# A change to a kernel

A Trainium2 kernel in Tile. Each change is traced through the code before it is run; then its result is given, and at the end why.

## The inputs

From the reference program:

~~~python
D_MODEL = 2048
BATCH = 1
SEQ = 512
DEPTH = 1
DEC_BATCH = 8
DEC_SEQ = 8
PAST_LEN = 512
PAGE_SIZE = 128
RET_HEADS = 4
RET_DK = 256
RET_DV = 256
RET_WIDTH = RET_HEADS * RET_DV
RET_CHUNK = 128
NSA_HEADS = 16
NSA_KV = 4
NSA_REP = NSA_HEADS // NSA_KV
HEAD_DIM = 64
NSA_WIDTH = NSA_HEADS * HEAD_DIM
CMP_LEN = 32
CMP_STRIDE = 16
CMP_HIDDEN = 256
SEL_BLK = 64
SEL_TOPK = 16
WINDOW = 512
WIN_QBLK = 128
SEL_QBLK = 32
SCALE = HEAD_DIM ** -0.5
D_MIX = RET_WIDTH + NSA_WIDTH
SPLITS = (RET_HEADS * RET_DK, RET_HEADS * RET_DK, RET_WIDTH, RET_WIDTH, NSA_WIDTH, 6 * NSA_KV * HEAD_DIM, 3 * NSA_HEADS)
D_IN = sum(SPLITS)
D_FF = 5632
CONV_W = 3
EPS = 1e-6
kernel_name = 'retnet_nsa_hymba_convffn_step'
_drawn_inputs = setup_inputs
def setup_inputs(seed: int = 0) -> dict:
    key = jax.random.key(seed)
    ks = iter(jax.random.split(key, 32))
    def nrm(shape, scale):
        return jax.random.normal(next(ks), shape, jnp.float32) * scale
    n_pages = PAST_LEN // PAGE_SIZE
    n_used = DEC_BATCH * n_pages
    n_pool = n_used + max(1, n_used // 4)
    win_buf = min(WINDOW, PAST_LEN)
    L = DEPTH
    return {
        'x_prompt': nrm((BATCH, SEQ, D_MODEL), 1.0),
        'x_sample': nrm((DEC_BATCH, DEC_SEQ, D_MODEL), 1.0),
        'cache_kv': nrm((L, n_pool, PAGE_SIZE, 4, NSA_KV, HEAD_DIM), 1.0),
        'cache_win': nrm((L, DEC_BATCH, win_buf, 2, NSA_KV, HEAD_DIM), 1.0),
        'state_ret': nrm((L, DEC_BATCH, RET_HEADS, RET_DK, RET_DV), 0.5),
        'state_conv': nrm((L, DEC_BATCH, CONV_W - 1, 2 * D_FF), 1.0),
        'page_table': jax.random.permutation(next(ks), n_pool)[:n_used].reshape(DEC_BATCH, n_pages).astype(jnp.int32),
        'g_attn': 1.0 + nrm((L, D_MODEL), 0.1),
        'w_in': nrm((L, D_MODEL, D_IN), D_MODEL ** -0.5),
        'q_norm': 1.0 + nrm((L, HEAD_DIM), 0.1),
        'k_norm_cmp': 1.0 + nrm((L, HEAD_DIM), 0.1),
        'k_norm_slc': 1.0 + nrm((L, HEAD_DIM), 0.1),
        'k_norm_win': 1.0 + nrm((L, HEAD_DIM), 0.1),
        'cmp_pe': nrm((L, 2, CMP_LEN, HEAD_DIM), 0.5),
        'cmp_w1': nrm((L, 2, CMP_LEN, HEAD_DIM, CMP_HIDDEN), (CMP_LEN * HEAD_DIM) ** -0.5),
        'cmp_b1': nrm((L, 2, CMP_HIDDEN), 0.01),
        'cmp_w2': nrm((L, 2, CMP_HIDDEN, HEAD_DIM), CMP_HIDDEN ** -0.5),
        'cmp_b2': nrm((L, 2, HEAD_DIM), 0.01),
        'ret_gn': 1.0 + nrm((L, RET_HEADS, RET_DV), 0.1),
        'w_out': nrm((L, D_MIX, D_MODEL), D_MIX ** -0.5),
        'g_ffn': 1.0 + nrm((L, D_MODEL), 0.1),
        'w_up': nrm((L, D_MODEL, 2 * D_FF), D_MODEL ** -0.5),
        'conv_w': nrm((L, CONV_W, 2 * D_FF), CONV_W ** -0.5),
        'conv_b': nrm((L, 2 * D_FF), 0.01),
        'w_down': nrm((L, D_FF, D_MODEL), D_FF ** -0.5),
    }
def setup_inputs(seed=0):
    import zlib
    import numpy as np
    out = dict(_drawn_inputs(seed))
    spreads = {}
    factors = {'q_norm': 3.494, 'k_norm_cmp': 8.0, 'cmp_b1': 8.0, 'cmp_b2': 8.0, 'conv_b': 8.0}
    for name, (base, spread) in spreads.items():
        noise = np.random.default_rng([zlib.crc32(name.encode()), seed]).standard_normal(out[name].shape)
        drawn = base * np.exp(spread * noise) if base else spread * noise
        out[name] = __import__('jax').numpy.asarray(drawn.astype(out[name].dtype))
    for name, factor in factors.items():
        out[name] = (out[name] * factor).astype(out[name].dtype)
    return out
~~~

## The kernel

This version passes the check below. Parts that the changes do not touch are left out, as marked.

~~~python
from collections import deque
from contextlib import ExitStack
import numpy as np
import concourse.bass as bass
from concourse import mybir
from concourse.bass import ds
F32 = mybir.dt.float32
F32R = mybir.dt.float32r
I32 = mybir.dt.int32
AF = mybir.ActivationFunctionType
ALU = mybir.AluOpType
AX = mybir.AxisListType
PSUM = bass.MemoryType.PSUM
DRAM = bass.MemoryType.DRAM
NT = 576
NP = 512
HB = 288
D_FF = 5632
EPS = 1e-6
FW = 594
WAIT, NOW = object(), object()
# ... lines 22 to 25 left out
class Stream:
    def __init__(self, k, raw_bufs, ahead):
        self.k = k
        self.raws = {}
        self.raw_order = []
        self.raw_tiles = {}
        self.chunks = []
        self.loaded = 0
        self.prepped = self.split = 0
        self.late = None
        self.used = 0
        self.raw_bufs = raw_bufs
        self.ahead = ahead
        self.parts = {}
        self.last_use = {}
    def add(self, key, ap, shape, sub):
        if key not in self.raws:
            self.raws[key] = (ap, shape)
            self.raw_order.append(key)
# ... lines 45 to 51 stand in the diff
        self.k.nc.sync.dma_start(out=t, in_=ap)
        self.raw_tiles[key] = t
        self.loaded += 1
# ... lines 55 to 61 stand in the diff
        lo = self.k.wpool.tile([128, 4, w], F32R, name="wlo", tag="wlo", bufs=self.ahead)
        self.k.nc.scalar.activation(hi, src, AF.Copy)
        self._lo()
        self.late = (hi, lo, src)
        self.parts[self.prepped] = (hi, lo)
        self.prepped += 1
    def _lo(self):
        if self.late:
            hi, lo, src = self.late
            self.k.nc.vector.tensor_tensor(lo, src, hi.bitcast(F32), ALU.subtract)
            self.late = None
# ... lines 73 to 82 stand in the diff
        if j >= self.split:
            self._lo()
        return self.parts.pop(j)
    def prep_to(self, n):
        while self.prepped < min(len(self.chunks), n):
            self._prep()
class Clock:
    def __init__(self):
        self.at = {"pe": 0.0, "dve": 0.0, "act": 0.0, "pool": 0.0, "sync": 0.0}
        self.written, self.read = {}, {}
        self.last = 0.0
    def issue(self, eng, outs, ins, cost, dma=0.0):
# ... lines 95 to 101 left out
        self.at[eng] = t + cost
# ... lines 103 to 111 left out
class Engine:
    def __init__(self, eng, clock, name, cost):
        self._eng, self._clock, self._name, self._cost = eng, clock, name, cost
    def __getattr__(self, f):
# ... lines 116 to 119 left out
        def call(*a, **kw):
            dma = f == "dma_start"
            c = 0.0 if dma else self._cost(f, a, kw)
            outs = [kw["out"] if "out" in kw else a[0]] + [kw[n] for n in ("accum_out",) if n in kw]
# ... lines 124 to 164 left out
        self.gen, self.time, self.last, self.eng, self.done = gen, time, last, "pe", False
class Kern:
# ... lines 167 to 171 left out
        self.threads = []
        self.flags = set()
        self.free = {}
        self.slots = {}
        self.held = set()
    def spawn(self, gen, now=False, first=False):
        k = self.clock
        th = Thread(gen, k.last + 180, k.last)
        self.threads.insert(0, th) if first else self.threads.append(th)
        if now:
            self.step(th)
        return th
    def join(self, *ths):
        while not all(t.done for t in ths):
            yield WAIT
    def step(self, th):
        k = self.clock
        while True:
# ... lines 190 to 214 left out
            else:
                t = k.ready(d) if d != 0 else th.last
# ... lines 217 to 222 left out
    def pump(self):
        k = self.clock.at
        for _ in range(6):
            if max(k["dve"], k["act"]) - k["pe"] > self.backlog:
                return
            for th in list(self.threads):
                if self.runs(th) and self.step(th):
                    break
# ... lines 231 to 244 stand in the diff
            return True
        return False
    def give(self, what):
        self.free[what] += 1
    def act(self, out, in_, func=AF.Copy, **kw):
        return self.nc.scalar.activation(out, in_, func, **kw)
    def sub(self, out, a, b):
        return self.nc.vector.tensor_tensor(out, a, b, ALU.subtract)
    def split(self, hi, lo, src):
        self.act(hi, src)
        self.sub(lo, src, hi.bitcast(F32))
    def split_ps(self, hi, lo, src, p):
        self.held.add(p.tensor.name)
        return self.spawn(self._split(hi, lo, src, p), first=True)
    def split_sb(self, hi, lo, src):
        return self.spawn(self._split(hi, lo, src), first=True)
    def _split(self, hi, lo, src, p=None):
# ... lines 262 to 273 left out
    def tr(self, out, in_):
        k = in_.shape[0]
        self.nc.tensor.transpose(out, in_, self.ident[:k, :k])
    def z(self, name="z"):
        return self.zpool.tile([128, NT], F32, name=name, tag="z")
    def ps(self, tag, shape=(128, 512)):
        t = self.psum.tile(list(shape), F32, name=tag, tag=tag, bufs=PSB[tag])
        self.slots.setdefault(tag, deque(maxlen=PSB[tag])).append(t.tensor.name)
        return t
# ... lines 283 to 289 left out
    def want(self, tag, shape=(128, 512), hold=False):
        yield tag
        while self.slot_free(tag) + 180 > self.clock.at["pe"]:
            yield tag
        t = self.ps(tag, shape)
        if hold:
            self.held.add(t.tensor.name)
        return t
    def done(self, t):
        self.held.discard(t.tensor.name)
    def zp(self):
        free = self.slot_free("zp")
        t = self.ps("zp", (128, 1024))
        self.clock.read[t.tensor.name] = free
        return t
    @staticmethod
    def halves(ps):
        return ps.rearrange("p (a b) -> p a b", a=2)[:, :, :HB]
    @staticmethod
    def h2(t):
# ... lines 310 to 324 stand in the diff
                    last = q == nq - 1 and i == 3
                    for n, (w, x) in enumerate(((hi, ahi), (lo, ahi), (hi, alo))):
                        for h in range(2):
                            self.mm(o[:M, 512 * h:512 * h + HB], w[:, i, :M], x[:, HB * h:HB * h + HB],
                                    first and n == 0, last and n == 2)
                        if n < 2:
                            self.pump()
# ... lines 332 to 338 stand in the diff
        ids = []
        for h in range(len(kts) // 8):
            r = kts[8 * h] * 128
            ap = w[r:r + 1024, c0:c0 + M].rearrange("(k p) c -> p k c", p=128)
            for s in range(2):
                ids.append(self.st.add((key, c0, h), ap, (8, M), lambda t, s=s: t[:, 4 * s:4 * s + 4, :]))
        return ids
    def add_pair(self, w, kts, c0, c1, key):
        ids = ([], [])
        for h in range(len(kts) // 8):
            r = kts[8 * h] * 128
            for s in range(2):
                for n, c in enumerate((c0, c1)):
# ... lines 352 to 373 stand in the diff
        nc.vector.memset(self.half, 0.0)
        for h in range(2):
# ... lines 376 to 437 stand in the diff
        if scale is None:
            self.nc.vector.tensor_tensor(self.h2(z[:M]), self.halves(ps)[:M], r, ALU.mult)
        else:
            self.nc.vector.scalar_tensor_tensor(self.h2(z[:M]), self.halves(ps)[:M], scale, r,
                                                op0=ALU.mult, op1=ALU.mult)
        return z
    def gates_done(self, ps):
        nc = self.nc
# ... lines 446 to 448 left out
        self.gsc = self.dram("gsc", (48, 64))
        nc.gpsimd.dma_start(out=self.gsc, in_=z[:48, NP:NT])
        self.gt = self.ppool.tile([128, 4, 48], F32, name="gt")
        yield "pe", z
        p = yield from self.want("fa", hold=True)
# ... lines 454 to 458 left out
    def norms(self, sq, w, sel, n):
# ... lines 460 to 487 left out
        outs = []
# ... lines 489 to 515 left out
    def kv_done(self, kind, gp, ps):
# ... lines 517 to 570 left out
    def add_post(self, gen):
        self.spawn(gen, now=True, first=True)
    def compress(self):
        nc, a = self.nc, self.a
        kv = a["cache_kv"][0].rearrange("n (p t) k g d -> n p t k (g d)", t=2)
        with ExitStack() as es:
# ... lines 577 to 600 left out
            for c in range(2):
# ... lines 602 to 604 left out
                for q in range(5):
                    if q < 4:
                        raws.append(pool.tile([128, 4, 256], F32, name="w1r", tag="pc", bufs=2))
# ... lines 608 to 613 left out
                for ch in range(3):
# ... lines 615 to 622 left out
                    ths = []
                    for s in range(3):
# ... lines 625 to 631 left out
                        for gp in range(2):
# ... lines 633 to 641 left out
                            else:
                                xr = self.z("xr")
# ... lines 644 to 715 left out
    def put_mix(self, kt, c0, src, w):
        hi, lo = self.zr("mh"), self.zr("ml")
# ... lines 718 to 756 left out
    def att_group(self, pool, st, g, dc, blk):
# ... lines 758 to 760 left out
        def load(kind, n):
            ld = pool.tile([128, 512], F32, name="ld", tag="ld", bufs=2)
            if kind == "v":
                nc.sync.dma_start(out=ld[:, :256].rearrange("p (a b) -> p a b", a=4),
                                  in_=self.vs[n, gp].rearrange("p (a b) -> p a b", a=4)[:, :, hs])
            elif kind == "q":
                for s in range(2):
                    nc.sync.dma_start(out=ld[64 * s:64 * s + 64],
                                      in_=self.qs[2 * g + n // 2][64 * (n % 2):64 * (n % 2) + 64])
            else:
                for s in range(2):
                    nc.sync.dma_start(out=ld[64 * s:64 * s + 64], in_=self.ks[n, gp][hs])
            return ld
# ... lines 774 to 891 left out
        ths = []
# ... lines 893 to 906 left out
        self.spawn(self.att_values(pool, st, g, r, half, spans, P, m, ths), first=True)
# ... lines 908 to 922 left out
        self.act(m, m, scale=-1.0)
# ... lines 924 to 969 left out
            st["mix"] = pool.tile([128, 512], F32, name="mx", tag="mx", bufs=2)
# ... lines 971 to 989 left out
            pool = es.enter_context(self.tc.tile_pool(name="dec", bufs=1, side="right"))
            st = {}
            bias = pool.tile([128, 552 + 520], F32, name="bias")
# ... lines 993 to 1045 left out
    def dec_scores(self, pool, st, b, bias, qf, kn, gd, md):
# ... lines 1047 to 1053 left out
        for br in range(2):
# ... lines 1055 to 1058 left out
            ths = [thq]
# ... lines 1060 to 1088 left out
        self.spawn(self.dec_values(pool, st, b, P, m, late, mr, gd, md), first=True)
    def dec_bias(self, P, p, bias, m, br, hf, w):
# ... lines 1091 to 1093 left out
        add = lambda c0, c1, col: self.nc.vector.tensor_tensor_reduce(
# ... lines 1095 to 1100 left out
    def dec_values(self, pool, st, b, P, m, late, mr, gd, md):
# ... lines 1102 to 1126 left out
        ths = [self.split_ps(pm[0], pm[1], p[:48, :128], p)]
# ... lines 1128 to 1130 left out
        for br in range(2):
# ... lines 1132 to 1135 left out
            c0 = (0, 560)[br]
# ... lines 1137 to 1169 left out
    def ret_done(self, kind, h, half, ps):
        nc = self.nc
        z = self.ev(ps, scale=0.0625 if kind == "k" else None)
        key = (kind, h)
        if half == 0:
            self.rd[key] = self.dram(f"r{kind}{h}", (128, 2 * NT))
        d = self.rd[key]
        if kind in "qk":
            if half == 0:
                self.rx1 = z
                return
            x1 = self.rx1
            yield 0
            t1, t2 = self.z("t1"), self.z("t2")
            tt = nc.vector.tensor_tensor
            tt(t1, x1, self.cos, ALU.mult)
            tt(t2, z, self.sin, ALU.mult)
            tt(t1, t1, t2, ALU.subtract)
            gt = nc.gpsimd.tensor_tensor
            gt(x1, x1, self.sin, ALU.mult)
            gt(z, z, self.cos, ALU.mult)
            gt(z, z, x1, ALU.add)
            nc.gpsimd.dma_start(out=d[:, :NT], in_=t1)
            nc.gpsimd.dma_start(out=d[:, NT:], in_=z)
        else:
            if kind == "g":
                self.act(z, z, AF.Silu)
            nc.gpsimd.dma_start(out=d[:, NT * half:NT * half + NT], in_=z)
        if half == 1:
            self.flags.add(f"r{kind}{h}")
        yield 0
# ... lines 1201 to 1222 left out
    def ret_head(self, pool, h, zeta, bm, xi, dmk, qx):
# ... lines 1224 to 1242 left out
        ths = [self.split_sb(k[0], k[1], kf)]
# ... lines 1244 to 1252 left out
        sm, ths = [], []
        yield "pe", q[1], k[1]
        for j in range(4):
# ... lines 1256 to 1260 left out
            sm.append([pool.tile([128, n], F32R, name=f"s{i}", tag=f"s{i}{j}") for i in range(2)])
# ... lines 1262 to 1312 left out
        of = pool.tile([128, 2, NT], F32, name="of", tag="ld", bufs=3)
# ... lines 1314 to 1362 left out
    def ret_gate(self, pool, h, of):
        while f"rg{h}" not in self.flags:
            yield WAIT
        rg = pool.tile([128, 2, NT], F32, name="rg", tag="ld", bufs=3)
# ... lines 1367 to 1390 left out
    def ret_samples(self, pool, h, S, load_state, kd, sd, vd, bm, qx, of, ths):
# ... lines 1392 to 1422 left out
        ss = pool.tile([64, 1], F32, name="ss", tag="ss")
# ... lines 1424 to 1426 left out
        self.act(ss, ss, AF.Sqrt, scale=1.0 / 256, bias=self.eps[:64])
        yield "dve", ss
        nc.vector.reciprocal(ss, ss)
        nc.vector.tensor_scalar(t, t, ss, None, op0=ALU.mult)
        yield "pe", t
        p = yield from self.want("fa", hold=True)
        for e in range(2):
            self.tr(p[:, 64 * e:64 * e + 64], t[:, 128 * e:128 * e + 128])
        yield "act", p
        self.act(of[:, :, NP:NT], p[:, :128].rearrange("p (e i) -> p e i", e=2))
        self.done(p)
        self.give("samples")
    def ret_state(self, h, b, S, p, load_state):
        sn = self.z("sn")[:, :512]
        yield "dve", p
        self.nc.vector.scalar_tensor_tensor(sn, S[b].rearrange("p a b -> p (a b)"), GAM[h] ** 8, p,
                                            op0=ALU.mult, op1=ALU.add)
        self.done(p)
        self.nc.gpsimd.dma_start(out=self.a["ret_sample"][0, b, h].rearrange("(k p) e -> p k e", p=128),
# ... lines 1446 to 1457 stand in the diff
        nc.vector.tensor_tensor(self.h2(h), self.halves(ps), self.h2(x), ALU.add)
        sq = self.z("sq")
        self.act(sq, h, AF.Square)
        if ot == 0:
# ... lines 1462 to 1470 stand in the diff
        self.acts[kt] = (hi, lo)
    def second_norm(self):
        r = yield from self.norms([self.ssq], NT, self.ones, 2048)
        self.nc.vector.tensor_copy(self.rstd[:, :NP], r[0])
        self.nc.vector.tensor_copy(self.rstd[:, NP:NT], r[1][:, 64:128])
        self.done(r[0])
        self.done(r[1])
    def ffn_consts(self):
        nc, a = self.nc, self.a
        pool = self.fpool
        self.cw = pool.tile([128, 4, 88], F32, name="cw")
# ... lines 1482 to 1491 left out
        src = a["state_conv"][0].rearrange("b r (f p) -> f (b r) p", p=128)
# ... lines 1493 to 1501 left out
        self.U = [[pool.tile([128, FW], F32, name=f"u{i}{s}") for s in range(2)] for i in range(2)]
        for i in range(2):
            for s in range(2):
                nc.gpsimd.memset(self.U[i][s][:, 0:2], 0.0)
        yield 0
    def conv(self, f, s, ps):
        nc = self.nc
        c = 44 * s + f
        U = self.U[f % 2][s]
        r = self.rstd
        tt = nc.vector.tensor_tensor
        d = U[:, NP + 2:FW].rearrange("p (b i) -> p b i", i=10)
        tt(U[:, 2:2 + HB], ps[:, :HB], r[:, :HB], ALU.mult)
        tt(U[:, 2 + HB:2 + NP], ps[:, 512:512 + NP - HB], r[:, HB:NP], ALU.mult)
        tt(d[:, :, 2:10], ps[:, 512 + NP - HB:512 + HB].rearrange("p (b t) -> p b t", b=8),
           r[:, NP:NT].rearrange("p (b t) -> p b t", b=8), ALU.mult)
        nc.gpsimd.tensor_copy(d[:, :, 0:2], self.prev[:, c].rearrange("p (b r) -> p b r", b=8))
        if f % 7 == 0:
# ... lines 1520 to 1555 stand in the diff
        nc.vector.tensor_tensor(h, self.halves(ps), h, ALU.add)
        if last:
            self.spawn(self.store_y(ot))
    def store_y(self, ot):
        nc, a = self.nc, self.a
        h = self.hT[:, ot]
        yt = self.fpool.tile([128, 4, 128], F32, name="yt", tag="yt", bufs=2)
        yd = self.fpool.tile([64, 128], F32, name="yd", tag="yd", bufs=2)
        p = yield from self.want("fa")
        for t in range(4):
            self.tr(p[:, 128 * t:128 * t + 128], h[:, 128 * t:128 * t + 128])
        self.act(yt, p.rearrange("p (a b) -> p a b", a=4))
        yield 0
        p = yield from self.want("f2")
        self.tr(p[:64, :128], h[:, NP:NT])
# ... lines 1571 to 1575 left out
    def run(self):
        tc, nc, a = self.tc, self.nc, self.a
        with ExitStack() as es:
# ... lines 1579 to 1586 left out
            self.acts = [None] * 16
            self.st = Stream(self, 2, 4)
            w_in, w_out, w_up, w_down = a["w_in"][0], a["w_out"][0], a["w_up"][0], a["w_down"][0]
            K16 = list(range(16))
            plan = []
            for kind in ("k_cmp", "v_cmp"):
                for gp in range(2):
                    plan.append(("kv", kind, gp, 5120 + 256 * KIND[kind] + 128 * gp))
            plan.append(("gates", None, None, 6656))
            for gp in range(2):
                for kind in ("k_slc", "k_win", "v_slc", "v_win"):
                    plan.append(("kv", kind, gp, 5120 + 256 * KIND[kind] + 128 * gp))
                for i in range(4):
                    plan.append(("q", 4 * gp + i, None, 4096 + 512 * gp + 128 * i))
            for h in range(4):
                for kind, c0 in (("q", 0), ("k", 1024), ("v", 2048)):
# ... lines 1603 to 1632 stand in the diff
            self.kdec = pp.tile([128, 2, 2, 64], F32, name="kdec")
            self.kcd = [pp.tile([128, 2, 8, 32], F32R, name=f"kcd{i}") for i in range(2)]
            self.kcp = pp.tile([128, 4, 32], F32, name="kcp")
            self.vcp = pp.tile([128, 4, 64], F32, name="vcp")
# ... lines 1637 to 1648 stand in the diff
                    self.add_post(self.gates_done(ps))
                elif p[0] == "q":
# ... lines 1651 to 1714 stand in the diff
        for ot in range(16):
            acts = [self.gs[4 * c + i] for i in range(4)]
            ps, = self.gemm([([downs[c][ot]], 128, [0, 1, 2, 3], acts)])
            self.down_done(ot, ps, c == 10)
        for i in range(4):
            self.gs.pop(4 * c + i)
    def add_down(self, w, c):
        ids = []
        for o2 in range(8):
            ap = w[512 * c:512 * c + 512, 256 * o2:256 * o2 + 256].rearrange("(k p) c -> p k c", p=128)
            for s in range(2):
                ids.append(self.st.add(("down", c, o2), ap, (4, 256), lambda t, s=s: t[:, :, 128 * s:128 * s + 128]))
        return ids
def constants():
    f = np.float32
    c = {"c_ident": np.eye(128, dtype=f)}
# ... lines 1731 to 1759 left out
    same = (i[:, None] // 8 == i[None] // 8) & (i[None] >= i[:, None])
# ... lines 1761 to 1781 left out
    for name, shape in _OUTS:
# ... lines 1783 to 1787 left out
~~~

## The check

Each version is built for the chip and then run in the instruction-level simulator with its race detector on. The run must end, and the outputs must be finite and agree with the reference within bounds. A version can fail by a data race, a semaphore race, a deadlock, NaN or inf, wrong values, a read of memory that it has not written, or a refusal by the build. The simulator fills memory that was never written with NaN and refuses most reads of bytes that still belong to an earlier tile. Tile gives a tile its slot at its first write; tiles of one tag take their slots in the order in which the code first writes them, while other ready work may be reordered; a deadlock over slots is found when the kernel is built. The race detector takes semaphore waits and drains, with what follows from them, as order. Queue order serves between TensorE's matmuls and transposes, except in the row-tile case below; on another engine it does not order a compute instruction's write after an earlier compute instruction's read, whatever the distance. It also counts as data races, when nothing orders them, two engines on one PSUM bank and 32-partition quadrant, reads included; two matmuls from different row tiles of one tiling mode into one bank and quadrant; and two Pool instructions in which different Q7 cores both read or both write the same 16 partitions, the cores being counted from each operand's start partition. A wait on an engine's compute instruction covers its earlier compute instructions. Most reads of SBUF or PSUM bytes last written under another tensor's name are refused, padding included.

## Change 1, to the kernel above

~~~diff
--- before.py
+++ after.py
@@ -45,7 +45,7 @@
         self.chunks.append((key, sub))
         self.last_use[key] = len(self.chunks) - 1
         return len(self.chunks) - 1
-    def _load(self):
+    def load(self):
         key = self.raw_order[self.loaded]
         ap, shape = self.raws[key]
         t = self.k.wpool.tile([128] + list(shape), F32, name="raw", tag="raw", bufs=self.raw_bufs)
@@ -55,7 +55,7 @@
     def _prep(self):
         key, sub = self.chunks[self.prepped]
         while key not in self.raw_tiles:
-            self._load()
+            self.load()
         src = sub(self.raw_tiles[key])
         w = src.shape[-1]
         hi = self.k.wpool.tile([128, 4, w], F32R, name="whi", tag="whi", bufs=self.ahead)
@@ -73,10 +73,7 @@
             self.split += 1
         done = sum(1 for q in self.raw_order[:self.loaded] if self.last_use[q] < self.split)
         while self.loaded < len(self.raw_order) and self.loaded - done < self.raw_bufs:
-            self._load()
-    def start(self):
-        while self.loaded < min(self.raw_bufs, len(self.raw_order)):
-            self._load()
+            self.load()
     def get(self, j):
         if j >= self.prepped:
             self.prep_to(j + 1)
@@ -231,14 +228,16 @@
             else:
                 return
     backlog = 5000.0
-    def drain(self):
+    def until(self, ok):
         idle = 0
-        while self.threads:
+        while not ok():
             th = min(self.threads, key=lambda t: t.time)
             self.clock.at["pe"] = max(self.clock.at["pe"], th.time)
             idle = 0 if self.step(th) else idle + 1
             if idle > 2000 * (len(self.threads) + 1):
                 raise RuntimeError("threads wait for what never comes")
+    def drain(self):
+        self.until(lambda: not self.threads)
     def take(self, what):
         if self.free[what] > 0:
             self.free[what] -= 1
@@ -310,15 +309,16 @@
         return t.rearrange("p (a b) -> p a b", a=2)
     def dram(self, name, shape):
         return self.dpool.tile(list(shape), F32, name=name)
-    def gemm(self, tiles, on_kt=None):
+    def gemm(self, tiles, on_kt=None, before=None, ahead=None):
         outs = [self.zp() for _ in tiles]
         nq = len(tiles[0][0])
         for q in range(nq):
             parts = [self.st.get(t[0][q]) for t in tiles]
             for i in range(4):
+                if before:
+                    before(tiles[0][2][4 * q + i])
                 for t, o, (hi, lo) in zip(tiles, outs, parts):
-                    kts = t[2]
-                    kt = kts[4 * q + i]
+                    kt = t[2][4 * q + i]
                     ahi, alo = self.acts[kt] if t[3] is None else t[3][kt]
                     M = t[1]
                     first = q == 0 and i == 0
@@ -332,7 +332,7 @@
                 if on_kt:
                     on_kt(tiles[0][2][4 * q + i])
                 if i == 3:
-                    self.st.prep_to(max(t[0][q] for t in tiles) + 1 + self.st.ahead)
+                    self.st.prep_to(max(t[0][q] for t in tiles) + 1 + (ahead or self.st.ahead))
                 self.pump()
         return outs
     def add_tile(self, w, kts, c0, M, key):
@@ -352,22 +352,26 @@
                     ap = w[r:r + 1024, c:c + 128].rearrange("(k p) c -> p k c", p=128)
                     ids[n].append(self.st.add((key, c, h), ap, (8, 128), lambda t, s=s: t[:, 4 * s:4 * s + 4, :]))
         return ids
-    def consts(self):
+    def consts(self, xp):
         nc, a, cp = self.nc, self.a, self.cpool
         self.ident = cp.tile([128, 128], F32, name="ident")
-        nc.scalar.dma_start(out=self.ident, in_=a["c_ident"])
-        rows = self.z("rows")[:82, :128]
+        nc.sync.dma_start(out=self.ident, in_=a["c_ident"])
         v = lambda n, p: a[n].rearrange("l (r c) -> (l r) c", c=p)
-        nc.scalar.dma_start(out=rows[0:16], in_=v("g_attn", 128))
-        nc.scalar.dma_start(out=rows[16:32], in_=v("g_ffn", 128))
-        nc.scalar.dma_start(out=rows[32:40], in_=a["ret_gn"].rearrange("l h (r c) -> (l h r) c", c=128))
-        nc.scalar.dma_start(out=rows[40:44], in_=a["cmp_b1"].rearrange("l c (r p) -> (l c r) p", p=128))
+        ga = xp.tile([16, 128], F32, name="ga")
+        nc.scalar.dma_start(out=ga, in_=v("g_attn", 128))
+        rows = self.rows = xp.tile([66, 128], F32, name="rows")
+        load = nc.gpsimd.dma_start
+        load(out=rows[0:16], in_=v("g_ffn", 128))
+        load(out=rows[16:24], in_=a["ret_gn"].rearrange("l h (r c) -> (l h r) c", c=128))
+        load(out=rows[24:28], in_=a["cmp_b1"].rearrange("l c (r p) -> (l c r) p", p=128))
         for i, n in enumerate(("q_norm", "k_norm_slc", "k_norm_win", "k_norm_cmp")):
             for s in range(2):
-                nc.scalar.dma_start(out=rows[44 + i:45 + i, 64 * s:64 * s + 64], in_=a[n])
+                load(out=rows[28 + i:29 + i, 64 * s:64 * s + 64], in_=a[n])
         for s in range(2):
-            nc.scalar.dma_start(out=rows[48:50, 64 * s:64 * s + 64], in_=a["cmp_b2"].rearrange("l c d -> (l c) d"))
-        nc.scalar.dma_start(out=rows[50:82], in_=a["cmp_pe"].rearrange("l c (k t) d -> (l c k) (t d)", t=2))
+            load(out=rows[32:34, 64 * s:64 * s + 64], in_=a["cmp_b2"].rearrange("l c d -> (l c) d"))
+        load(out=rows[34:66], in_=a["cmp_pe"].rearrange("l c (k t) d -> (l c k) (t d)", t=2))
+        self.page = cp.tile([1, 32], I32, name="page")
+        load(out=self.page, in_=a["page_table"].rearrange("b p -> (b p)").rearrange("(o n) -> o n", o=1))
         self.eps = cp.tile([128, 1], F32, name="eps")
         nc.vector.memset(self.eps, EPS)
         self.half = cp.tile([128, 2], F32, name="half")
@@ -376,62 +380,81 @@
             nc.vector.memset(self.half[64 * h:64 * h + 64, h:h + 1], 1.0)
         self.ones = cp.tile([128, 1], F32, name="ones")
         nc.vector.memset(self.ones, 1.0)
-        self.page = cp.tile([1, 32], I32, name="page")
-        nc.scalar.dma_start(out=self.page, in_=a["page_table"].rearrange("b p -> (b p)").rearrange("(o n) -> o n", o=1))
         self.vec = cp.tile([128, 82], F32, name="vec")
         p = self.ps("f2")
-        self.tr(p[:, :82], rows)
-        nc.vector.tensor_copy(self.vec, p[:, :82])
-        self.qg8 = cp.tile([128, 1], F32, name="qg8")
-        nc.vector.tensor_scalar(self.qg8, self.vec[:, 44:45], 0.125, None, op0=ALU.mult)
+        self.tr(p[:, :16], ga)
+        self.act(self.vec[:, :16], p[:, :16])
+    def more_consts(self):
+        p = self.ps("f2")
+        self.tr(p[:, :66], self.rows)
+        self.act(self.vec[:, 16:82], p[:, :66])
+        self.qg8 = self.cpool.tile([128, 1], F32, name="qg8")
+        self.nc.vector.tensor_scalar(self.qg8, self.vec[:, 44:45], 0.125, None, op0=ALU.mult)
     def root(self, out, in_, n):
         self.act(out, in_, AF.Sqrt, scale=1.0 / n, bias=self.eps[:in_.shape[0]])
         self.nc.vector.reciprocal(out, out)
-    def load_x(self):
+    def x_start(self, xp):
         nc, a = self.nc, self.a
-        self.rstd = self.cpool.tile([128, NT], F32, name="rstd")
-        with self.tc.tile_pool(name="xp", bufs=1, side="right") as xp:
-            xs = []
-            for t in range(5):
-                n = 128 if t < 4 else 64
-                x = xp.tile([128, 2048], F32, name=f"x{t}")
-                src = a["x_prompt"][0, 128 * t:128 * t + 128] if t < 4 else a["x_sample"].rearrange("b t d -> (b t) d")
-                nc.sync.dma_start(out=x[:n], in_=src)
-                xs.append(x)
-            self.st.start()
-            ss = xp.tile([128, 5], F32, name="ss")
-            junk = xp.tile([128, 2048], F32, name="junk")
-            for t in range(5):
-                n = 128 if t < 4 else 64
-                nc.vector.scalar_tensor_tensor(junk[:n], xs[t][:n], 1.0, xs[t][:n], op0=ALU.mult, op1=ALU.mult,
-                                               accum_out=ss[:n, t:t + 1])
-            self.xT = []
-            for kt in range(16):
-                p = self.zp()
-                for t in range(5):
-                    n = 128 if t < 4 else 64
-                    self.tr(p[:, 128 * t:128 * t + n], xs[t][:n, 128 * kt:128 * kt + 128])
-                hi = self.apool.tile([128, NT], F32R, name=f"ah{kt}", tag=f"ah{kt}")
-                lo = self.apool.tile([128, NT], F32R, name=f"al{kt}", tag=f"al{kt}")
-                g = self.vec[:, kt:kt + 1]
-                self.act(hi, p[:, :NT], scale=g)
-                nc.vector.scalar_tensor_tensor(lo, p[:, :NT], g, hi.bitcast(F32), op0=ALU.mult, op1=ALU.subtract)
-                self.acts[kt] = (hi, lo)
-                xt = self.z("xt")
-                if kt % 2:
-                    self.act(xt, p[:, :NT])
-                else:
-                    nc.vector.tensor_copy(xt, p[:, :NT])
-                d = self.dram(f"xT{kt}", (128, NT))
-                nc.gpsimd.dma_start(out=d, in_=xt)
-                self.xT.append(d)
-            self.root(ss[:, 0:4], ss[:, 0:4], 2048)
-            self.root(ss[:64, 4:5], ss[:64, 4:5], 2048)
-            p = self.zp()
-            for t in range(5):
-                n = 128 if t < 4 else 64
-                self.tr(p[:, 128 * t:128 * t + n], ss[:n, t:t + 1].to_broadcast([n, 128]))
-            nc.vector.tensor_copy(self.rstd, p[:, :NT])
+        self.xs, self.xT = [], []
+        for b in range(4):
+            c = slice(512 * b, 512 * b + 512)
+            x = xp.tile([128, 4, 512], F32, name=f"x{b}")
+            d = xp.tile([64, 512], F32, name=f"d{b}")
+            nc.sync.dma_start(out=x, in_=a["x_prompt"][0, :, c].rearrange("(t p) c -> p t c", p=128))
+            nc.sync.dma_start(out=d, in_=a["x_sample"].rearrange("b t d -> (b t) d")[:, c])
+            self.xs.append((x, d))
+            if b < 2:
+                self.st.load()
+        self.ss = xp.tile([128, 4, 4], F32, name="ss")
+        self.ssd = xp.tile([64, 4], F32, name="ssd")
+        self.junk = [xp.tile([128, 512], F32, name=f"junk{i}") for i in range(2)]
+    def x_tile(self, kt):
+        nc = self.nc
+        b, i = kt // 4, kt % 4
+        x, d = self.xs[b]
+        p = self.ps("fa")
+        for t in range(4):
+            self.tr(p[:, 128 * t:128 * t + 128], x[:, t, 128 * i:128 * i + 128])
+        if i == 0:
+            self.px = self.ps("f2")
+            for n in range(4):
+                self.tr(self.px[:, 64 * n:64 * n + 64], d[:, 128 * n:128 * n + 128])
+        pd = self.px[:, 64 * i:64 * i + 64]
+        hi = self.apool.tile([128, NT], F32R, name=f"ah{kt}", tag=f"ah{kt}")
+        lo = self.apool.tile([128, NT], F32R, name=f"al{kt}", tag=f"al{kt}")
+        xt = self.z("xt")
+        g = self.vec[:, kt:kt + 1]
+        for src, c in ((p, slice(0, NP)), (pd, slice(NP, NT))):
+            self.act(hi[:, c], src, scale=g)
+            nc.vector.scalar_tensor_tensor(lo[:, c], src, g, hi.bitcast(F32)[:, c], op0=ALU.mult, op1=ALU.subtract)
+            if kt % 2:
+                self.act(xt[:, c], src)
+            else:
+                nc.vector.tensor_copy(xt[:, c], src)
+        self.acts[kt] = (hi, lo)
+        dst = self.dram(f"xT{kt}", (128, NT))
+        nc.gpsimd.dma_start(out=dst, in_=xt)
+        self.xT.append(dst)
+        for t in ([i] if i < 3 else [3, 4]):
+            src, o = (x[:, t], self.ss[:, t, b:b + 1]) if t < 4 else (d, self.ssd[:, b:b + 1])
+            j = self.junk[t % 2][:src.shape[0]]
+            if t % 2:
+                self.act(j, src, AF.Square, accum_out=o)
+            else:
+                nc.vector.scalar_tensor_tensor(j, src, 1.0, src, op0=ALU.mult, op1=ALU.mult, accum_out=o)
+    def x_norm(self):
+        nc = self.nc
+        r = self.cpool.tile([128, 5], F32, name="xr")
+        nc.vector.tensor_reduce(out=r[:, 0:4], in_=self.ss, axis=AX.X, op=ALU.add)
+        nc.vector.tensor_reduce(out=r[:64, 4:5], in_=self.ssd, axis=AX.X, op=ALU.add)
+        self.root(r[:, 0:4], r[:, 0:4], 2048)
+        self.root(r[:64, 4:5], r[:64, 4:5], 2048)
+        p, pd = self.ps("fa"), self.ps("fa")
+        for t in range(4):
+            self.tr(p[:, 128 * t:128 * t + 128], r[:, t:t + 1].to_broadcast([128, 128]))
+        self.tr(pd[:, :64], r[:64, 4:5].to_broadcast([64, 128]))
+        nc.vector.tensor_copy(self.rstd[:, :NP], p)
+        nc.vector.tensor_copy(self.rstd[:, NP:], pd[:, :64])
     def ev(self, ps, M=128, scale=None):
         z = self.z()
         r = self.h2(self.rstd[:M])
@@ -1446,12 +1469,29 @@
                                  in_=sn.rearrange("p (k e) -> p k e", k=2))
         if b + 2 < 8:
             load_state(b + 2)
-    def load_mix(self, kt):
-        hi = self.apool.tile([128, NT], F32R, name=f"ah{kt}", tag=f"ah{kt}")
-        lo = self.apool.tile([128, NT], F32R, name=f"al{kt}", tag=f"al{kt}")
-        self.nc.sync.dma_start(out=hi.bitcast(F32), in_=self.mixh[kt])
-        self.nc.sync.dma_start(out=lo.bitcast(F32), in_=self.mixl[kt])
-        self.acts[kt] = (hi, lo)
+    def slot(self, k):
+        return [self.apool.tile([128, NT], F32R, name=f"a{n}{k}", tag=f"a{n}{k}") for n in "hl"]
+    def load_mix(self, kt, queue):
+        t = self.slot(kt)
+        for x, d in zip(t, (self.mixh[kt], self.mixl[kt])):
+            queue.dma_start(out=x.bitcast(F32), in_=d)
+        self.mixs[kt] = t
+    def load_heads(self):
+        for h in range(4):
+            while f"mix{h}" not in self.flags:
+                yield WAIT
+            for e in range(2):
+                self.load_mix(2 * h + e, self.nc.gpsimd)
+            yield NOW
+    def xload(self, ot, pool, tags):
+        if ot < 16:
+            x = pool.tile([128, NT], F32, name="xr", tag=tags[ot % 2])
+            self.nc.sync.dma_start(out=x, in_=self.xT[ot])
+            return x
+    def part_done(self, ot, ps, x):
+        h = self.z("hx")
+        self.nc.vector.tensor_tensor(self.h2(h), self.halves(ps), self.h2(x), ALU.add)
+        self.nc.gpsimd.dma_start(out=self.xT[ot], in_=h)
     def out_done(self, ot, ps, x):
         nc = self.nc
         h = self.hT[:, ot]
@@ -1462,9 +1502,8 @@
             nc.vector.tensor_copy(self.ssq, sq)
         else:
             nc.vector.tensor_tensor(self.ssq, self.ssq, sq, ALU.add)
-    def split_h(self, kt):
-        hi = self.apool.tile([128, NT], F32R, name=f"ah{kt}", tag=f"ah{kt}")
-        lo = self.apool.tile([128, NT], F32R, name=f"al{kt}", tag=f"al{kt}")
+    def split_h(self, kt, k):
+        hi, lo = self.slot(k)
         g = self.vec[:, 16 + kt:17 + kt]
         self.act(hi, self.hT[:, kt], scale=g)
         self.nc.vector.scalar_tensor_tensor(lo, self.hT[:, kt], g, hi.bitcast(F32), op0=ALU.mult, op1=ALU.subtract)
@@ -1520,36 +1559,51 @@
             self.cst[s] = self.fpool.tile([128, 18, 7], F32, name="cst", tag=f"cst{s}", bufs=1)
         tail = bass.AP(tensor=U.tensor, offset=U[:, NP:NP + 1].offset, ap=[U.ap[0], [10, 9], [1, 2]])
         nc.gpsimd.tensor_copy(self.cst[s][:, :, f % 7].rearrange("p (k r) -> p k r", r=2), tail)
-        C = self.fpool.tile([128, FW - 2], F32, name="C", tag=f"C{s}", bufs=1)
-        w = self.cw
-        self.act(C, U[:, 2:FW], AF.Identity, scale=w[:, 2, c:c + 1], bias=w[:, 3, c:c + 1])
-        for j in range(2):
-            nc.vector.scalar_tensor_tensor(C, U[:, j:j + FW - 2], w[:, j, c:c + 1], C, op0=ALU.mult, op1=ALU.add)
-        if s == 0:
-            self.act(C, C, AF.Silu)
-        return C
-    def tails(self, f, s):
-        nc, a = self.nc, self.a
-        n = f % 7 + 1
-        p = yield from self.want("f2")
-        self.tr(p[:126, :128], self.cst[s].rearrange("p k j -> p (k j)"))
-        t = self.fpool.tile([126, 128], F32, name="ct", tag="ct", bufs=2)
-        self.act(t, p[:126, :128])
-        f0 = (44 * s + f - n + 1) * 128
-        for k in range(18):
-            dst = a["conv_prompt"][0, 0, k] if k < 2 else a["conv_sample"][0, (k - 2) // 2, k % 2]
-            nc.sync.dma_start(out=dst[f0:f0 + 128 * n].rearrange("(j p) -> j p", p=128), in_=t[7 * k:7 * k + n])
-        yield 0
-    def gate_mul(self, f, A, B):
+    def gated(self, f):
         nc = self.nc
+        w, C = self.cw, []
+        for s in range(2):
+            U, c = self.U[f % 2][s], 44 * s + f
+            t = self.fpool.tile([128, FW - 2], F32, name="C", tag=f"C{s}", bufs=1)
+            yield "act", U
+            self.act(t, U[:, 2:FW], AF.Identity, scale=w[:, 2, c:c + 1], bias=w[:, 3, c:c + 1])
+            yield "dve", t
+            for j in range(2):
+                nc.vector.scalar_tensor_tensor(t, U[:, j:j + FW - 2], w[:, j, c:c + 1], t, op0=ALU.mult, op1=ALU.add)
+            if s == 0:
+                yield "act", t
+                self.act(t, t, AF.Silu)
+            C.append(t)
+        A, B = C
         g = self.z("g")
+        yield "dve", A, B
         nc.vector.tensor_tensor(g[:, :NP], A[:, :NP], B[:, :NP], ALU.mult)
         d = lambda t: bass.AP(tensor=t.tensor, offset=t[:, NP + 2:NP + 3].offset, ap=[t.ap[0], [10, 8], [1, 8]])
         nc.vector.tensor_tensor(g[:, NP:NT].rearrange("p (b t) -> p b t", b=8), d(A), d(B), ALU.mult)
         hi = self.fpool.tile([128, NT], F32R, name="gh", tag="gh", bufs=5)
         lo = self.fpool.tile([128, NT], F32R, name="gl", tag="gl", bufs=5)
-        self.split(hi, lo, g)
+        yield "act", g
+        self.act(hi, g)
+        yield "dve", hi
+        self.sub(lo, g, hi.bitcast(F32))
         self.gs[f] = (hi, lo)
+    def tails(self, f, s):
+        nc, a = self.nc, self.a
+        n = f % 7 + 1
+        yield self.cst[s]
+        p = yield from self.want("f2", hold=True)
+        self.tr(p[:126, :128], self.cst[s].rearrange("p k j -> p (k j)"))
+        t = self.fpool.tile([126, 128], F32, name="ct", tag="ct", bufs=2)
+        yield "act", p
+        self.act(t, p[:126, :128])
+        self.done(p)
+        d = self.dram(f"ct{f}{s}", (126, 128))
+        nc.gpsimd.dma_start(out=d, in_=t)
+        cols = slice((44 * s + f - n + 1) * 128, (44 * s + f + 1) * 128)
+        d = d.rearrange("(k j) p -> k j p", j=7)[:, :n]
+        for rows, dst in ((slice(0, 2), a["conv_prompt"][0, 0]),
+                          (slice(2, 18), a["conv_sample"][0].rearrange("b r c -> (b r) c"))):
+            nc.gpsimd.dma_start(out=dst[:, cols].rearrange("k (j p) -> k j p", p=128), in_=d[rows])
     def down_done(self, ot, ps, last):
         nc = self.nc
         h = self.h2(self.hT[:, ot])
@@ -1603,30 +1657,39 @@
                     for half in range(2):
                         plan.append(("ret", kind, (h, half), c0 + 256 * h + 128 * half))
             rg = [("ret", "g", (h, half), 3072 + 256 * h + 128 * half) for h in range(4) for half in range(2)]
-            plan += rg[:6]
+            plan += rg
             jobs = [(p, self.add_tile(w_in, K16, p[3], 48 if p[0] == "gates" else 128, "in")) for p in plan]
-            last_in = (rg[6:], self.add_pair(w_in, K16, rg[6][3], rg[7][3], "in"))
-            KO = list(range(8, 16)) + list(range(8))
             n_up = 44
-            outs = [self.add_pair(w_out, KO, 0, 128, "out")]
-            outs += [self.add_tile(w_out, KO, 128 * o, 128, "out") for o in range(2, 14)]
-            outs.append(self.add_pair(w_out, KO, 14 * 128, 15 * 128, "out"))
-            KU = K16
+            outs = [[self.add_tile(w_out, list(range(k, k + 8)), 128 * o, 128, "out") for o in range(16)]
+                    for k in (8, 0)]
             ups, downs = [], []
             for f in range(44):
-                ups.append([self.add_tile(w_up, KU, c, 128, "up") for c in (128 * f, D_FF + 128 * f)])
+                ups.append([self.add_tile(w_up, K16, c, 128, "up") for c in (128 * f, D_FF + 128 * f)])
                 if f % 4 == 0 and f:
                     downs.append(self.add_down(w_down, f // 4 - 1))
             downs.append(self.add_down(w_down, 10))
-            self.consts()
-            self.load_x()
-            self.st.prep_to(4)
+            self.rstd = self.cpool.tile([128, NT], F32, name="rstd")
+            with tc.tile_pool(name="xp", bufs=1, side="right") as xp:
+                self.consts(xp)
+                self.x_start(xp)
+                self.x_tile(0)
+                self.st.prep_to(1)
+                self.x_tile(1)
+                def before(kt):
+                    if kt + 2 < 16:
+                        self.x_tile(kt + 2)
+                    if kt % 4 == 1:
+                        self.st.prep_to(kt // 4 + 2)
+                p, ids = jobs.pop(0)
+                ps, = self.gemm([(ids, 128, K16, None)], before=before, ahead=1)
+                self.x_norm()
+                self.more_consts()
             mid = es.enter_context(ExitStack())
             self.ppool = mid.enter_context(tc.tile_pool(name="nsa", bufs=1, side="right"))
             pp = self.ppool
             self.spool = pp
-            self.cos = pp.tile([128, NT], F32, name="cos")
-            self.sin = pp.tile([128, NT], F32, name="sin")
+            self.cos = pp.tile([128, NT], F32, name="cos", tag="cos")
+            self.sin = pp.tile([128, NT], F32, name="sin", tag="sin")
             nc.sync.dma_start(out=self.cos, in_=a["c_cos"])
             nc.sync.dma_start(out=self.sin, in_=a["c_sin"])
             self.qdec = pp.tile([128, 8, 64], F32, name="qdec")
@@ -1637,12 +1700,16 @@
             self.qs, self.ks, self.vs, self.vdec, self.xcs, self.rd = {}, {}, {}, {}, {}, {}
             self.mixh = [self.dram(f"mixh{k}", (128, NT)) for k in range(16)]
             self.mixl = [self.dram(f"mixl{k}", (128, NT)) for k in range(16)]
-            for b in range(8):
-                nc.gpsimd.dma_start(out=a["win_sample"].rearrange("l b t k g d -> (l b) t (k g d)")[b, 0:504],
-                                    in_=a["cache_win"][0, b, 8:512].rearrange("t k g d -> t (k g d)"))
+            self.add_post(self.kv_done(p[1], p[2], ps))
             self.spawn(self.background())
-            for p, ids in jobs:
-                ps, = self.gemm([(ids, 48 if p[0] == "gates" else 128, K16, None)])
+            self.mixs = {}
+            for n, (p, ids) in enumerate(jobs):
+                last = n == len(jobs) - 1
+                if last:
+                    self.until(lambda: "dec" in self.flags)
+                    self.spawn(self.load_heads())
+                ps, = self.gemm([(ids, 48 if p[0] == "gates" else 128, K16, None)],
+                                on_kt=(lambda kt: kt < 8 or self.load_mix(kt, nc.sync)) if last else None)
                 if p[0] == "kv":
                     self.add_post(self.kv_done(p[1], p[2], ps))
                 elif p[0] == "gates":
@@ -1651,64 +1718,64 @@
                     self.add_post(self.q_done(p[1], ps))
                 else:
                     self.add_post(self.ret_done(p[1], *p[2], ps))
-            ps = self.gemm([(ids, 128, K16, None) for ids in last_in[1]])
-            for p, o in zip(last_in[0], ps):
-                self.add_post(self.ret_done(p[1], *p[2], o))
-            self.drain()
             if self.stop == "mix":
+                self.drain()
                 for k in range(16):
                     for n, d in (("mixh", self.mixh), ("mixl", self.mixl)):
                         nc.sync.dma_start(out=self.dbg[n][k], in_=d[k])
                 return
+            x = [self.xload(ot, pp, ("cos", "sin")) for ot in range(2)]
+            for ot in range(16):
+                ps, = self.gemm([(outs[0][ot], 128, list(range(8, 16)), self.mixs)])
+                self.part_done(ot, ps, x.pop(0))
+                x.append(self.xload(ot + 2, pp, ("cos", "sin")))
+            self.drain()
             mid.close()
-            for kt in KO:
-                self.load_mix(kt)
-            self.finish(es, outs, ups, downs, KO)
+            self.finish(es, outs[1], ups, downs)
     def background(self):
         yield from self.compress()
         yield from self.attend()
         yield from self.decode()
         yield from self.retention()
-    def finish(self, es, outs, ups, downs, KO):
+    def finish(self, es, outs, ups, downs):
         tc, nc, a = self.tc, self.nc, self.a
         self.fpool = es.enter_context(tc.tile_pool(name="ffn", bufs=1, side="right"))
         self.hT = self.fpool.tile([128, 16, NT], F32, name="hT")
-        self.ssq = self.z("ssq")
+        self.ssq = self.fpool.tile([128, NT], F32, name="ssq", tag="C0", bufs=1)
         self.spawn(self.ffn_consts())
         self.cst = [None, None]
-        def xload(ot):
-            x = self.z("xr")
-            nc.sync.dma_start(out=x, in_=self.xT[ot])
-            return x
-        x0, x1 = xload(0), xload(1)
-        ps = self.gemm([(ids, 128, KO, None) for ids in outs[0]])
-        self.out_done(0, ps[0], x0)
-        self.out_done(1, ps[1], x1)
-        for ot in range(2, 14):
-            x = xload(ot)
-            ps, = self.gemm([(outs[ot - 1], 128, KO, None)])
-            self.out_done(ot, ps, x)
-        self.drain()
-        x0, x1 = xload(14), xload(15)
-        ps = self.gemm([(ids, 128, KO, None) for ids in outs[13]])
-        for kt in range(14):
-            self.split_h(kt)
-        self.out_done(14, ps[0], x0)
-        self.out_done(15, ps[1], x1)
-        self.split_h(14)
-        self.split_h(15)
-        self.spawn(self.second_norm())
+        x = [self.xload(ot, self.fpool, ("x0", "C1")) for ot in range(2)]
+        K16 = list(range(16))
+        for ot in range(16):
+            free = (lambda kt: kt < 7 and self.split_h(kt + 8, kt)) if ot == 15 else None
+            ps, = self.gemm([(outs[ot], 128, K16[:8], self.mixs)], on_kt=free)
+            self.out_done(ot, ps, x.pop(0))
+            x.append(self.xload(ot + 2, self.fpool, ("x0", "C1")))
+            if ot < 8:
+                self.split_h(ot, ot + 8)
+        self.split_h(15, 7)
+        norm = self.spawn(self.second_norm(), first=True)
         self.gs = {}
-        self.drain()
-        K16 = list(range(16))
+        win = a["win_sample"].rearrange("l b t k g d -> (l b) t (k g d)")
+        rest, ths = None, []
         for f in range(44):
-            C = [self.conv(f, s, self.gemm([(ups[f][s], 128, K16, None)])[0]) for s in range(2)]
-            self.gate_mul(f, *C)
+            for s in range(2):
+                ps, = self.gemm([(ups[f][s], 128, K16, None)])
+                if f == 0 and s == 0:
+                    self.until(lambda: norm.done and not self.threads)
+                self.conv(f, s, ps)
+            self.until(lambda: rest is None or rest.done)
+            rest = self.spawn(self.gated(f), first=True)
             if f % 7 == 6 or f == 43:
                 for s in range(2):
                     self.spawn(self.tails(f, s))
+            if 2 <= f < 18:
+                b, t = (f - 2) // 2, 252 * (f % 2)
+                nc.gpsimd.dma_start(out=win[b, t:t + 252],
+                                    in_=a["cache_win"][0, b, 8 + t:260 + t].rearrange("t k g d -> t (k g d)"))
             if f % 4 == 0 and f:
                 self.down(f // 4 - 1, downs)
+        self.until(lambda: rest.done)
         self.down(10, downs)
         self.drain()
     def down(self, c, downs):
~~~

### Trace

**Step 1. Hunks in order.**
- `Stream._load` becomes `load`, and `start` goes (tag `raw`, `raw_bufs` slots).
- `drain` is built on a new `until(ok)`.
- `gemm` gains `before` and `ahead`; `add_tile` itself is unchanged.
- `consts(xp)` loads `ga` and `rows` on other queues; `more_consts` does the second transpose (tag `f2`).
- `load_x` becomes `x_start`, `x_tile`, `x_norm`, using PSUM tags `fa` and `f2` and pool `xp`.
- `slot`, `load_mix(kt, queue)`, `load_heads`, `xload`, `part_done` are added: tags `ah*`/`al*`, DRAM tiles `xT*`.
- `split_h(kt, k)` picks the slot.
- `conv` is cut into `conv` and a thread `gated`; `tails` stores through a DRAM tile.
- `run`: all `rg` jobs become single tiles; `w_out` is streamed in two halves of K; the tags `cos`/`sin` are reused for `xload`.
- `finish`: second half of the output product, `split_h` interleaved, `win_sample` copies spread over f.

**Step 2. Stream at the start.** `Stream(self, 2, 4)` has two raw slots. `x_start` calls `self.st.load()` for b = 0 and 1, so `loaded` = 2. The first job has chunks 0 to 3 over two raws. `prep_to(1)` makes chunk 0; `get(0)` finds `j >= split` and calls `_lo`. At kt = 1 `prep_to(2)` makes chunk 1; at kt = 5 `prep_to(3)`, at kt = 9 `prep_to(4)`, and the last q asks for 3 + 1 + 1 = 5. Once `split` is 2, raw 0 (`last_use` 1) counts as done, so raw 2 may load into its slot, after both of its readers were traced. The `whi` ring of 4 suffices.

**Step 3. x_tile.** Is `acts[kt]` present before its matmul? Tiles 0 and 1 are made ahead, and `before(kt)` makes kt + 2, up to 15 at kt = 13. Transposes write [128, 128] blocks of `fa` and four 64-column blocks of `f2`. They do not accumulate, so clearing `has_written` across the bank harms nothing. ScalarE and VectorE both read `p`, and Tile orders two engines on one bank of one tile. In `scalar_tensor_tensor` only `src` is in PSUM, and `g` and `hi` are in SBUF, which the Trainium skill's PSUM page allows (one PSUM tensor input). `ssd` is [64, 4] with `d` on 64 partitions, so shapes agree. `r[:64, 4:5]` is written before its read, and rows 64 to 127 of that column are never read.

**Step 4. consts.** `rows` has 16 + 8 + 4 + 4 + 2 + 32 = 66 rows, landing in `vec` columns 16 to 81. The old indices 16, 32, 40, 44, 48 and 50 each equal the new row + 16. All 66 rows by 128 columns are filled: the four norms and `cmp_b2` come in two 64-wide halves.

**Step 5. The split w_out plan.** The new lines are
`outs = [[self.add_tile(w_out, list(range(k, k + 8)), 128 * o, 128, "out") for o in range(16)] for k in (8, 0)]`.
Inside `add_tile`, `for h in range(len(kts) // 8)` now runs only h = 0, and the chunk is registered by `self.st.add((key, c0, h), ap, (8, M), ...)`.

For k = 8, o = 0 the key is `("out", 0, 0)` with r = 8·128 = 1024. For k = 0, o = 0 the key is again `("out", 0, 0)`, with r = 0. Does something else tell the two apart? The key holds neither r nor `kts`. `add` says `if key not in self.raws:` before it stores `ap` and appends to `raw_order`. So the second pass stores nothing: rows 0 to 1023 of `w_out` are never in the stream, and all 32 chunks of the second half refer to the raws of the first. The former plan had 16 kts per tile, so h = 0 and 1 kept keys distinct. The suspicion stays open and goes on to its effect.

**Step 6. Effect on the raw slots.** Let B be the first `out` chunk. Raw o of `out` is read by chunks B + 2o and B + 2o + 1, and again by B + 32 + 2o and B + 33 + 2o. `self.last_use[key]` is overwritten to B + 33 + 2o.

- `out` raws 0 and 1 load normally as the last jobs' raws become done. Then `loaded - done` is 2, and neither counts as done until `split` passes B + 33, so the read-ahead loop stops.
- Chunk B + 4 needs raw 2. `while key not in self.raw_tiles: self.load()` forces it. `raw_tiles` is never popped in the printed lines. `wpool.tile(..., tag="raw", bufs=2)` makes a third live tile, which must take the slot of raw 0 or of raw 1.
- At chunk B + 32, `key` is in `raw_tiles`, so `src = sub(self.raw_tiles[key])` takes the old raw 0 tile and traces a ScalarE read and a VectorE subtract on it.

So the release of raw 0, which depends on all accessors of the tile, comes after the reads of chunks B + 32 and B + 33.

**Step 7. Does that close a cycle?** The load of raw 2 is its tile's first write and needs the slot of raw 0 or, failing that, of raw 1. Raw 1 is held likewise until B + 35. Raw 0 is released after `activation(hi, src, AF.Copy)` of B + 32. That `hi` is a `whi` tile in a ring of 4, first written in code order after the `whi` tiles of B + 4 to B + 31. The `whi` of B + 4 is written by an activation reading raw 2. Hence: raw 2 load → release of raw 0 → activation of B + 32 → `whi` order → activation of B + 4 → raw 2 load. No reordering breaks it, because `whi` first writes keep the code order. Tile finds this while building.

**Step 8. Remaining places.**
- `xload` on tags `cos`/`sin`: `ret_done` for q and k reads them, and those jobs precede the eight `rg` jobs, whose pumps step those threads first. The tiles are the same size.
- `part_done` writes `xT[ot]` after its `xload`; `xT[ot]` is a Tile DRAM tile, so the order is tracked.
- `load_heads` and `until` rest on flags `dec` and `mix{h}`, set in lines left out.
- `split_h(ot, ot + 8)` replaces mix slots 8 to 15, whose last readers are in the first half. At o = 15, `split_h(kt + 8, kt)` runs after kt's matmuls were traced, and kt = 7 waits for `split_h(15, 7)`.
- With `ups`, the key includes c and both h values, so no clash; `down` keys include c and o2.
- `gated` for f is finished by `until` before f + 1's is spawned, and `U` alternates by f % 2, so a reused `U` has its readers traced.

**Step 9. Weighing.** The key clash of step 5 is certain. Had slots allowed it, the second half would multiply mix rows 0 to 7 by weight rows 1024 to 2047 and give wrong values. The slot cycle is met earlier, at build, on every schedule. The forecast is a deadlock over the `raw` slots.

Verdict before the run: it deadlocks (chance of passing: 3 in 100).

### Result

The version deadlocked.

~~~text
DeadlockException: Deadlock detected!
Tile raw_15218 (needed by I-15219, InstDMACopy from kernel.py::127) is waiting for a slot of tag 'raw' (without tag= or offset=, a tile's tag is its name) of pool 'w' (bufs=2); all of that tag's slots are held by raw_14884, raw_15001.
If the tiles on a line above must be live at the same time, raise bufs= for their tag or give some of them another tag.
  line 1851, in kernel: with _tile.TileContext(nc) as tc:
~~~

## Trying a fix

Steps 5 to 7 found this fault: by their account raw_15218, loaded by I-15219, is `out` raw 2, and raw_14884 and raw_15001, raws 0 and 1, hold both slots. The key must carry the row offset; `add_pair`, now uncalled in the printed lines, has the same slip.

~~~diff
--- before.py
+++ after.py
@@ -342,5 +342,5 @@
             ap = w[r:r + 1024, c0:c0 + M].rearrange("(k p) c -> p k c", p=128)
             for s in range(2):
-                ids.append(self.st.add((key, c0, h), ap, (8, M), lambda t, s=s: t[:, 4 * s:4 * s + 4, :]))
+                ids.append(self.st.add((key, c0, r), ap, (8, M), lambda t, s=s: t[:, 4 * s:4 * s + 4, :]))
         return ids
     def add_pair(self, w, kts, c0, c1, key):
@@ -351,5 +351,5 @@
                 for n, c in enumerate((c0, c1)):
                     ap = w[r:r + 1024, c:c + 128].rearrange("(k p) c -> p k c", p=128)
-                    ids[n].append(self.st.add((key, c, h), ap, (8, 128), lambda t, s=s: t[:, 4 * s:4 * s + 4, :]))
+                    ids[n].append(self.st.add((key, c, r), ap, (8, 128), lambda t, s=s: t[:, 4 * s:4 * s + 4, :]))
         return ids
     def consts(self, xp):
~~~

With `r` in the key, the two halves give 32 `out` raws of two adjacent chunks each, in the order of use, and the second half loads rows 0 to 1023. Raw 0 is then free once chunk B + 1 is split, so raw 2 gets its slot. The `in` and `up` keys stay distinct by rows 0 and 1024. No tile grows. A second fault in the `finish` part, such as the reuse of tags `C0` and `C1` or the late `tails` threads, may still show; it seems less likely than a pass. Chance of passing: 77 in 100.

The patched version passed the check.

The run confirms that keys with the row offset remove the deadlock, and that the whole change then passes, though not on a chip. That raw_15218 is `out` raw 2 stays a reading, since the message prints no keys. The patch cures the fault and gives up no part of the change. The hunk in `add_pair`, uncalled in the printed lines, was not tested alone. No further place of this slip shows in the printed lines.

## Why change 1 failed

The deciding rule has two parts: by the check, tiles of one tag are first written in code order, and a tile's slot opens only after every use of the tile that holds it. A cached load must therefore not gain readers further ahead in the chunk order than the `raw` ring of two allows. Before the change every call of `add_tile` and `add_pair` had 16 kts, so h = 0 and 1 stood for two different row offsets, 0 and 1024 with `K16` and 1024 and 0 with `KO`, and kept the keys apart.

On a chip. The build stops while the instructions are being ordered, so no program exists and nothing reaches a chip.

The trace in hindsight. Step 1 is wrong in two details that do not bear on the result: `ga` stays on `nc.scalar`, the queue that loaded `g_attn` before, while `rows` moves to `nc.gpsimd`; and `load_mix` is changed, not added. Step 5 decided the case by running `add_tile` for k = 8 and k = 0, and steps 6 and 7 turned the clash into the slot cycle; these three hold.

The wrong values that step 9 foresaw were not reached, because the build stopped first. The patched version does not have them, since r separates the keys. In step 8 the flags `dec` and `mix{h}` rested on left-out lines. The waits on them are Python loops that run while the kernel is traced. The exception came at the `with _tile.TileContext(nc) as tc:` line, on leaving the context after the tracing, so they were met in the failing build as well as in the patched one.

To carry over. When a loop over K is cut into separate calls, check that the key of each cached load still tells the source rows apart, for instance by the row offset: a call-local index such as h restarts at 0 and can merge two loads. The second call then gets the first call's data, and the first tile's lifetime can stretch past its slot ring.
